# A change to a kernel

A Trainium2 kernel in raw Bass. Each change is traced through the code before it is run; then its result is given, and at the end why.

## The inputs

From the reference program:

~~~python
D_MODEL = 1024
BATCH = 1
SEQ = 512
DEPTH = 2
D_MIX = D_MODEL
D_CONV = D_MIX // 2
CONV_WIDTH = 31
CONV_PAD = CONV_WIDTH // 2
HEAD_DIM = 64
N_Q_HEADS = (D_MIX - D_CONV) // HEAD_DIM
N_KV_HEADS = 2
GQA_GROUP = N_Q_HEADS // N_KV_HEADS
D_ATTN = N_Q_HEADS * HEAD_DIM
D_KV = N_KV_HEADS * HEAD_DIM
D_IN = 2 * D_CONV + D_ATTN + 2 * D_KV
WINDOW = 128
BLOCK = 128
D_FF = 2816
EPS = 1e-6
kernel_name = "hybrid_conformer_conv_swa_alibi_macaron"
_drawn_inputs = setup_inputs
def setup_inputs(seed: int = 0) -> dict:
    key = jax.random.key(seed)
    ks = jax.random.split(key, 24)
    f32 = jnp.float32
    def nrm(k, shape, scale):
        return jax.random.normal(k, shape, f32) * scale
    def gain(k, shape):
        return 1.0 + 0.02 * jax.random.normal(k, shape, f32)
    return {
        "x": jax.random.normal(ks[0], (BATCH, SEQ, D_MODEL), f32),
        "ffn1_norm": gain(ks[1], (DEPTH, D_MODEL)),
        "ffn1_w_gate": nrm(ks[2], (DEPTH, D_MODEL, D_FF), D_MODEL ** -0.5),
        "ffn1_w_up": nrm(ks[3], (DEPTH, D_MODEL, D_FF), D_MODEL ** -0.5),
        "ffn1_w_down": nrm(ks[4], (DEPTH, D_FF, D_MODEL), D_FF ** -0.5),
        "mix_norm": gain(ks[5], (DEPTH, D_MODEL)),
        "w_in": nrm(ks[6], (DEPTH, D_MODEL, D_IN), D_MODEL ** -0.5),
        "conv_w": nrm(ks[7], (DEPTH, CONV_WIDTH, D_CONV), CONV_WIDTH ** -0.5),
        "conv_b": nrm(ks[8], (DEPTH, D_CONV), 0.01),
        "conv_ln_g": gain(ks[9], (DEPTH, D_CONV)),
        "conv_ln_b": nrm(ks[10], (DEPTH, D_CONV), 0.01),
        "attn_sink": nrm(ks[11], (DEPTH, N_Q_HEADS), 0.5),
        "out_norm_conv": gain(ks[12], (DEPTH, D_CONV)),
        "out_norm_attn": gain(ks[13], (DEPTH, D_ATTN)),
        "w_out": nrm(ks[14], (DEPTH, D_MIX, D_MODEL), D_MIX ** -0.5),
        "ffn2_norm": gain(ks[15], (DEPTH, D_MODEL)),
        "ffn2_w_gate": nrm(ks[16], (DEPTH, D_MODEL, D_FF), D_MODEL ** -0.5),
        "ffn2_w_up": nrm(ks[17], (DEPTH, D_MODEL, D_FF), D_MODEL ** -0.5),
        "ffn2_w_down": nrm(ks[18], (DEPTH, D_FF, D_MODEL), D_FF ** -0.5),
        "final_norm": gain(ks[19], (D_MODEL,)),
    }
def setup_inputs(seed=0):
    import zlib
    import numpy as np
    out = dict(_drawn_inputs(seed))
    spreads = {}
    factors = {'ffn1_norm': 4.496,
     'conv_b': 3.895,
     'conv_ln_g': 12.707,
     'conv_ln_b': 27.69,
     'out_norm_conv': 18.704,
     'out_norm_attn': 16.702,
     'ffn2_norm': 7.03,
     'final_norm': 8.002}
    for name, (base, spread) in spreads.items():
        noise = np.random.default_rng([zlib.crc32(name.encode()), seed]).standard_normal(out[name].shape)
        drawn = base * np.exp(spread * noise) if base else spread * noise
        out[name] = __import__('jax').numpy.asarray(drawn.astype(out[name].dtype))
    for name, factor in factors.items():
        out[name] = (out[name] * factor).astype(out[name].dtype)
    return out
~~~

## The kernel

This version passes the check below. Parts that the changes do not touch are left out, as marked.

~~~python
import math
from contextlib import ExitStack
import numpy as np
import concourse.bass as bass
from concourse import mybir
P = 128
D_MODEL, SEQ, DEPTH, D_FF = 1024, 512, 2, 2816
D_CONV, CONV_WIDTH, HEAD_DIM = 512, 31, 64
N_Q_HEADS, N_KV_HEADS = 8, 2
GROUP = N_Q_HEADS // N_KV_HEADS
CONV_PAD = CONV_WIDTH // 2
EPS = 1e-6
MASKED = 1e30
ND = D_MODEL // P
NF = D_FF // P
NC = D_CONV // P
NB = SEQ // P
RING = 4
BANKS = 4
# ... lines 20 to 29 left out
STATS = ["ffn1", "mix", "mean", "var", "attn", "conv", "ffn2"]
ROOTS = [s for s in STATS if s != "mean"]
G_MIX, G_FFN2, G_NEXT = 0, 8, 16
CONV_W = 24
CONV_B = CONV_W + NC * CONV_WIDTH
LN_G, LN_B, G_CONV, G_ATTN = CONV_B + 4, CONV_B + 8, CONV_B + 12, CONV_B + 16
SINK = CONV_B + 20
N_PAR = SINK + N_Q_HEADS
# ... lines 38 to 41 left out
I32 = mybir.dt.int32
def keys_of(b):
    first = max(0, b - 1)
# ... lines 45 to 50 stand in the diff
    turns = [("scores", g, c) for g in range(AHEAD) for c in range(GROUP)]
    for g in range(2 * NB):
        for c in range(GROUP):
            turns.append(("turned", g, c))
            if g + AHEAD < 2 * NB:
# ... lines 56 to 58 left out
ATT_BANKS = 6
N_GROUPS = 2 * NB
N_UNITS = N_GROUPS * GROUP
# ... lines 62 to 68 left out
def encoder(nc, xT, first_gain, params, w_gu, w_down, w_in, w_out, out):
    with ExitStack() as ctx:
        def sb(name, shape, dt=F32, stack=ctx):
            return stack.enter_context(nc.sbuf_tensor(name, shape, dt))
        def sem(name):
            return ctx.enter_context(nc.semaphore(name))
        x = sb("x", [P, ND, SEQ])
        xs_hi = sb("xs_hi", [P, ND, SEQ], F32R)
# ... lines 77 to 81 left out
        sq = sb("sq", [P, SEQ])
        sq_sum = sb("sq_sum", [P, SEQ])
        zero = sb("zero", [P, 1])
        pool_taps = sb("pool_taps", [P, SEQ])
        std = sb("std", [P, SEQ])
        rstd = sb("rstd", [P, SEQ])
        std_token = sb("std_token", [P, NB])
        rstd_token = sb("rstd_token", [P, NB])
        dist = sb("dist", [P, 3 * P])
        ident = sb("ident", [P, P])
        ones = sb("ones", [P, P])
        q_scale = sb("q_scale", [P, NC])
        eps = sb("eps", [P, 1])
        gain0 = sb("gain0", [P, ND])
        par = sb("par", [P, N_PAR])
# ... lines 97 to 106 left out
        with ExitStack() as region:
# ... lines 108 to 117 left out
            v_hi = sb("v_hi", [P, NB, P], F32R, region)
            v_lo = sb("v_lo", [P, NB, P], F32R, region)
            y_attn = sb("y_attn", [P, NC, SEQ], F32, region)
        probs = [prob[:, i] for i in range(2)]
        probs.append(work[:].rearrange("p m n -> p (m n)")[:, 0:GROUP * 3 * P]
                     .rearrange("p (c n) -> p c n", c=GROUP))
# ... lines 124 to 129 stand in the diff
            result = sb("result", [P, ND, SEQ], F32, region)
            dist_int = sb("dist_int", [P, 3 * P], I32, region)
            dist_neg = sb("dist_neg", [P, 3 * P], F32, region)
        x_squares = result
        bank = [ctx.enter_context(nc.psum_tensor(f"bank{i}", [P, SEQ], F32)) for i in range(8)]
        att_bank, side_bank = bank[4:7] + [bank[0], bank[2], bank[3]], bank[7]
        landed = [sem(f"landed{i}") for i in range(RING)]
        gain_landed = sem("gain_landed")
        x_landed = [sem(f"x_landed{i}") for i in range(4)]
        par_landed = sem("par_landed")
        hi_made = sem("hi_made")
        split = sem("split")
# ... lines 142 to 148 left out
        x_made = sem("x_made")
        x_half = sem("x_half")
        x_hi_made = sem("x_hi_made")
# ... lines 152 to 154 left out
        spread = sem("spread")
        rstd_copied = sem("rstd_copied")
        squared = sem("squared")
        sq_added = sem("sq_added")
        stat_made = sem("stat_made")
        std_made = sem("std_made")
        rstd_made = sem("rstd_made")
# ... lines 162 to 190 left out
        y_split = sem("y_split")
        y_squared = sem("y_squared")
        centred = sem("centred")
# ... lines 194 to 200 stand in the diff
        def turn_no(l, n):
            return l * LAYER_TURNS + n
        def stat_no(l, name):
            return l * len(STATS) + STATS.index(name)
        def root_no(l, name):
            return l * len(ROOTS) + ROOTS.index(name)
        def prep_no(l, which):
            return l * 3 + which
# ... lines 209 to 212 left out
        FFNS = [(0, 0, 0, 0, "ffn1"), (FFN_SLOTS + MIX_SLOTS, FFN_TURNS + MIX_TURNS, NF, 2, "ffn2")]
        MIX_S, MIX_T = FFN_SLOTS, FFN_TURNS
        stat_bank = {"attn": side_bank, "mean": att_bank[0], "var": att_bank[1], "conv": att_bank[2]}
        block = ctx.enter_context(nc.Block())
        @block.sync
        def _(sp):
            def load(l, n, r, src, width):
                sp.wait_ge(split, slot_no(l, n) + 1)
                sp.dma_start(stage[:, r, 0:width], src).then_inc(landed[r], 16)
            def ffn_loads(l, which, base):
# ... lines 223 to 226 left out
                if which == 0:
                    sp.wait_ge(x_split, prep_no(l, 0) * ND + ND)
                    sp.dma_start(par[:], params[bass.ds(l, 1)].rearrange("o p n -> p (o n)")).then_inc(par_landed, 16)
                with sp.Fori(0, ND) as m:
# ... lines 231 to 235 left out
            with sp.Fori(0, DEPTH) as l:
                ffn_loads(l, 0, 0)
                for s, (t, *half) in enumerate(IN_SLOTS):
# ... lines 239 to 241 left out
                    load(l, MIX_S + s, s % RING, src, width)
                for s in range(8):
                    src = w_out[bass.ds(l, 1), s].rearrange("o p n -> p (o n)")
# ... lines 245 to 257 stand in the diff
            nc.gpsimd.affine_select(out=ident[:], in_=ident[:], compare_op=ALU.not_equal, fill=1.0, base=0,
                                    pattern=[[-1, P]], channel_multiplier=1).then_inc(consts_p, 1)
            pool.wait_ge(consts_v, 3)
# ... lines 261 to 263 left out
            nc.gpsimd.affine_select(out=dist[:], in_=dist[:], compare_op=ALU.is_ge, fill=MASKED, base=2 * P,
                                    pattern=[[-1, 3 * P]], channel_multiplier=1).then_inc(consts_p, 1)
            def low(l, n, r):
# ... lines 267 to 278 stand in the diff
                    for j in range(4):
                        low(l, base + i * 4 + j + RING, j)
                at = base + 2 * NF
                for j in range(4):
                    low(l, at + RING + j, j)
                add_square(next_prep, 0, first=True)
                with pool.Fori(1, ND - 1) as m:
                    for j in range(4):
                        low(l, at + m * 4 + RING + j, j)
                    add_square(next_prep, m)
                if not last:
                    for j in range(4):
# ... lines 291 to 296 stand in the diff
                add_square(prep_no(l, 0), ND - 1)
                ffn_steps(l, 0, prep_no(l, 1), last=False)
                def mix_low(s):
                    low(l, MIX_S + s + RING, s % RING)
                def add_products(first, count):
                    for n in range(first, first + count):
# ... lines 303 to 308 left out
                        start = zero[:, 0:1].to_broadcast([P, SEQ])
                        nc.gpsimd.tensor_tensor(pool_taps[:], start if t == 0 else pool_taps[:], product[n % 2][:],
                                                ALU.add).then_inc(tap_added, 1)
                def normalise(g):
                    n = keys_of(g // 2)[1] * P
                    for c in range(GROUP // 2, GROUP):
                        unit = probs[g % PROBS][:, c, 0:n]
                        pool.wait_ge(exped, l * N_UNITS + g * GROUP + c + 1)
                        pool.wait_ge(r_den_made, l * N_GROUPS + g + 1)
                        nc.gpsimd.tensor_tensor(unit, unit, r_den[:, g % PROBS, c:c + 1].to_broadcast([P, n]),
                                                ALU.mult).then_inc(normed_p, 1)
# ... lines 320 to 333 left out
                for t in range(12):
                    mix_low(t)
# ... lines 336 to 338 left out
                mix_low(12)
                mix_low(13)
# ... lines 341 to 343 left out
                for g in range(N_GROUPS - 1):
                    normalise(g + 1)
                    add_products(done, P_SPREAD[11 + g])
                    done += P_SPREAD[11 + g]
                    if g == 1:
# ... lines 349 to 359 stand in the diff
                        pool.wait_ge(evicted, turn_no(l, MIX_T + OUT_A_TURN + m) + 1 + BANKS)
                        nc.gpsimd.tensor_tensor(x[:, m, :], x[:, m, :], work[:, m % BANKS, :],
                                                ALU.add).then_inc(x_half, 1)
# ... lines 363 to 373 stand in the diff
                act.wait_ge(landed[r], uses * 16 + 16)
                act.wait_ge(used, slot_no(l, n) + 1)
# ... lines 376 to 386 stand in the diff
                nc.scalar.activation(std[:], source[:], ACT.Sqrt, bias=eps[:], scale=1.0 / count).then_inc(std_made, 1)
            def ffn_steps(l, base, turns, name, last):
                root(l, name, side_bank, D_MODEL)
                with act.Fori(0, NF // 2) as i:
                    for j in range(2):
                        f = i * 2 + j
                        high(l, base + f * 2 + RING, 2 * j, uses_of(l, base // RING + 1 + i, 0))
                        act.wait_ge(evicted, turn_no(l, turns + f * 2) + 1 + BANKS)
                        nc.scalar.activation(work[:, 2 * j, :], work[:, 2 * j, :], ACT.Silu).then_inc(silu_made, 1)
                        high(l, base + f * 2 + 1 + RING, 2 * j + 1, uses_of(l, base // RING + 1 + i, 0))
                at = base + 2 * NF
                def down(m):
                    for j in range(4):
                        high(l, at + m * 4 + RING + j, j, uses_of(l, at // RING + 1 + m, 0))
                with act.Fori(0, ND - 1) as m:
                    down(m)
                if not last:
                    down(ND - 1)
            act.dma_start(gain0[:], first_gain).then_inc(gain_landed, 16)
            for i in range(4):
# ... lines 407 to 417 stand in the diff
                ffn_steps(l, 0, 0, "ffn1", last=False)
                def mix_high(s):
                    high(l, MIX_S + s + RING, s % RING, uses_of(l, (MIX_S + s) // RING + 1, 0))
                def tile_ready(t):
                    act.wait_ge(evicted, turn_no(l, MIX_T + t) + 1 + BANKS)
                def gate_tanh(t):
                    tile_ready(t)
                    nc.scalar.activation(work[:, t % BANKS, :], work[:, t % BANKS, :], ACT.Tanh,
                                         scale=0.5).then_inc(tanh_made, 1)
                def exp_scores(g, c):
# ... lines 428 to 431 left out
                    nc.scalar.activation(unit, unit, ACT.Exp, bias=neg_max[:, g % PROBS, c:c + 1], scale=-1.0,
                                         accum_out=p_sum[:, g % PROBS, c:c + 1]).then_inc(exped, 1)
                def exp_sink(g):
                    act.wait_ge(sink_ready, l * N_GROUPS + g + 1)
                    nc.scalar.activation(sink_exp[:, g % PROBS, :], sink_arg[:, g % PROBS, :], ACT.Exp).then_inc(sink_exped, 1)
                def normalise(g):
                    act.wait_ge(r_den_made, l * N_GROUPS + g + 1)
                    act.wait_ge(exped, l * N_UNITS + g * GROUP + GROUP)
                    for c in range(GROUP // 2):
                        unit = probs[g % PROBS][:, c, 0:keys_of(g // 2)[1] * P]
                        nc.scalar.activation(unit, unit, ACT.Copy, scale=r_den[:, g % PROBS, c:c + 1]).then_inc(normed_a, 1)
                def products(first, count):
                    for n in range(first, first + count):
# ... lines 445 to 449 left out
                        nc.scalar.activation(product[n % 2][:], glu[:, c, t:t + SEQ], ACT.Copy,
                                             scale=par[:, at:at + 1]).then_inc(tap_product, 1)
                def turned_high(g, c):
                    n = keys_of(g // 2)[1]
                    act.wait_ge(turned, l * N_UNITS + g * GROUP + c + 1)
                    if g >= 2 and c == 0:
                        act.wait_ge(o_made, l * N_GROUPS + g - 1)
                    src = att_bank[ATT["turned", g, c] % ATT_BANKS][:, 0:n * P].rearrange("p (k q) -> p k q", q=P)
                    nc.scalar.activation(pt_hi[:, g % 2, 0:n, c, :], src, ACT.Copy).then_inc(pt_hi_made, 1)
                root(l, "mix", side_bank, D_MODEL)
                done = 0
                for t in range(12):
# ... lines 462 to 465 left out
                    elif name == "k":
                        tile_ready(t)
                        nc.scalar.activation(k_hi[:], work[:, t % BANKS, :], ACT.Copy).then_inc(qk_hi, 1)
                    elif name[0] == "q":
                        c = int(name[1])
                        tile_ready(t)
                        nc.scalar.activation(q_hi[:, c, :], work[:, t % BANKS, :], ACT.Copy).then_inc(qk_hi, 1)
                        if c == 0:
                            act.wait_ge(v_turned, l + 1)
                            nc.scalar.activation(v_hi[:].rearrange("p b d -> p (b d)"), side_bank[:],
                                                 ACT.Copy).then_inc(v_hi_made, 1)
# ... lines 477 to 495 left out
                for g in range(N_GROUPS):
                    p = P_SPREAD[11 + g] if g + 1 < N_GROUPS else 0
                    for c in range(GROUP):
                        turned_high(g, c)
                        if c and g + AHEAD < N_GROUPS:
                            exp_scores(g + AHEAD, c - 1)
                        elif c == 0 and g and g + 1 < N_GROUPS:
                            exp_scores(g + 1, GROUP - 1)
                            exp_sink(g + 1)
                        if c == 2 and g + 1 < N_GROUPS:
                            normalise(g + 1)
# ... lines 507 to 516 stand in the diff
                    nc.scalar.activation(std_token[:], source[:, 0:NB], ACT.Sqrt, bias=eps[:],
                                         scale=1.0 / D_CONV).then_inc(std_made, 1)
                def square_channels(c):
                    act.wait_ge(centred, l * NC + c + 1)
                    nc.scalar.activation(channel_squares[:, c, :], y_conv[:, c, :], ACT.Square).then_inc(y_squared, 1)
                def high_attention(c):
                    nc.scalar.activation(xs_hi[:, c, :], y_attn[:, c, :], ACT.Copy,
                                         scale=par[:, G_ATTN + c:G_ATTN + c + 1]).then_inc(y_hi_made, 1)
                square_channels(0)
                square_channels(1)
                act.wait_ge(o_evicted, l * N_GROUPS + N_GROUPS)
                high_attention(0)
                high_attention(1)
                square_channels(2)
                high_attention(2)
                high_attention(3)
# ... lines 533 to 539 stand in the diff
                    act.wait_ge(ln_scaled, l * NC + c + 1)
                    nc.scalar.activation(y_conv[:, c, :], y_conv[:, c, :], ACT.Silu,
                                         bias=par[:, LN_B + c:LN_B + c + 1],
                                         scale=par[:, LN_G + c:LN_G + c + 1]).then_inc(ln_silu, 1)
                    act.wait_ge(ln_silu, l * NC + c + 1)
                    nc.scalar.activation(y_hi[:, c, :], y_conv[:, c, :], ACT.Copy,
                                         scale=par[:, G_CONV + c:G_CONV + c + 1]).then_inc(y_hi_made, 1)
                mix_high(17)
                for c in range(NC):
                    nc.scalar.activation(squares[:, c, :], y_conv[:, c, :], ACT.Square).then_inc(y_squared, 1)
# ... lines 550 to 562 stand in the diff
            dve.sem_inc(rstd_made, 1)
            nc.vector.memset(ones[:], 1.0).then_inc(consts_v, 1)
            dve.wait_ge(consts_p, 1)
            nc.vector.tensor_copy(dist[:], dist_int[:]).then_inc(consts_v, 1)
            dve.wait_ge(consts_v, 2)
            nc.vector.tensor_scalar(dist_neg[:], dist[:], -1.0, None, ALU.mult)
            nc.vector.memset(eps[:], EPS)
# ... lines 570 to 577 left out
            def split_x(prep, m, gain, gain_at):
                dve.wait_ge(x_hi_made, prep * ND + m + 1)
# ... lines 580 to 582 left out
            def recip(l, name, to=rstd):
                dve.wait_ge(std_made, root_no(l, name) + 1)
                nc.vector.reciprocal(to[:], std[:]).then_inc(rstd_made, 1)
            def rstd_ready(l, name):
                dve.wait_ge(rstd_made, root_no(l, name) + 2)
            def tile_summed(l, slot):
                dve.wait_ge(used, slot_no(l, slot) + 1 + RING)
            def scale_tile(b, w, inc=1):
                nc.vector.tensor_tensor(work[:, w, :], bank[b][:], rstd[:], ALU.mult).then_inc(evicted, inc)
            def own(l, turn):
                dve.wait_ge(evicted, turn_no(l, turn) + 1 + BANKS)
            def ffn_steps(l, base, turns, h_base, prep, name, gain_at):
                recip(l, name)
                with dve.Fori(0, NF // 2) as i:
                    rstd_ready(l, name)
                    for j in range(2):
# ... lines 599 to 605 left out
                        nc.vector.tensor_tensor(work[:, 2 * j + 1, :], work[:, 2 * j, :], work[:, 2 * j + 1, :],
                                                ALU.mult).then_inc(h_made, 1)
                        dve.wait_ge(h_made, h_no + 1)
                        nc.vector.tensor_scalar(chunk(h_hi, f), work[:, 2 * j + 1, :], 1.0, None,
                                                ALU.mult).then_inc(h_hi_made, 1)
# ... lines 611 to 613 left out
                with dve.Fori(0, ND // 4) as i:
                    dve.wait_ge(par_landed, l * 16 + 16)
                    for j in range(4):
                        m = i * 4 + j
                        tile_summed(l, base + 2 * NF + m * 4 + 3)
                        nc.vector.scalar_tensor_tensor(chunk(x, m), bank[j][:], 0.5, chunk(x, m), ALU.mult,
                                                       ALU.add).then_inc(evicted, 1)
                        own(l, turns + 2 * NF + m)
                        high_x(m, par, gain_at)
                        split_x(prep, m, par, gain_at)
                        dve.wait_ge(sq_added, prep * ND + m)
                        nc.vector.tensor_tensor(sq[:], chunk(x, m), chunk(x, m), ALU.mult).then_inc(squared, 1)
            def high_x(m, gain, gain_at):
                nc.vector.tensor_scalar(chunk(xs_hi, m), chunk(x, m), column(gain, gain_at + m), None,
                                        ALU.mult).then_inc(x_hi_made, 1)
            dve.wait_ge(gain_landed, 16)
            for m in range(ND):
                if m % 2 == 0:
# ... lines 632 to 637 stand in the diff
                    dve.wait_ge(sq_added, m)
                nc.vector.tensor_tensor(sq_sum[:], x_squares[:, 0, :] if m == 1 else sq_sum[:], x_squares[:, m, :],
                                        ALU.add).then_inc(sq_added, 2 if m == 1 else 1)
            with dve.Fori(0, DEPTH) as l:
                ffn_steps(l, 0, 0, 0, prep_no(l, 1), "ffn1", G_MIX)
# ... lines 643 to 646 left out
                def tile(t, inc=1):
                    in_summed(t)
                    if IN_TILES[t][0] == "a":
                        nc.vector.scalar_tensor_tensor(work[:, t % BANKS, :], bank[t % BANKS][:], 0.5, rstd[:],
                                                       ALU.mult, ALU.mult).then_inc(evicted, inc)
# ... lines 652 to 658 left out
                def gate(c):
# ... lines 660 to 662 left out
                    nc.vector.scalar_tensor_tensor(glu[:, c, CONV_PAD:CONV_PAD + SEQ], work[:, tg % BANKS, :], 1.0,
                                                   work[:, ta % BANKS, :], ALU.add, ALU.mult).then_inc(glu_made, 1)
                def taps(first, count):
                    for n in range(first, first + count):
# ... lines 667 to 681 left out
                        elif t == 1:
                            nc.vector.tensor_scalar(into, h, w, None, ALU.mult).then_inc(tapped, 1)
                        else:
                            nc.vector.scalar_tensor_tensor(into, h, w, into, ALU.mult, ALU.add).then_inc(tapped, 1)
# ... lines 686 to 695 left out
                def bias_scores(g, c, first_tap, n_taps):
                    b, kv = divmod(g, 2)
                    first, n = keys_of(b)
# ... lines 699 to 719 left out
                def denominators(g):
                    dve.wait_ge(sink_exped, l * N_GROUPS + g + 1)
# ... lines 722 to 724 left out
                    dve.wait_ge(den_made, l * N_GROUPS + g + 1)
                    nc.vector.reciprocal(r_den[:, g % PROBS, :], den[:, g % PROBS, :]).then_inc(r_den_made, 1)
# ... lines 727 to 732 left out
                def evict_o(g):
                    b, kv = divmod(g, 2)
                    rows = slice(HEAD_DIM * kv, HEAD_DIM * (kv + 1))
                    dve.wait_ge(o_made, l * N_GROUPS + g + 1)
                    nc.vector.tensor_copy(y_attn[rows, :, b * P:(b + 1) * P],
                                          side_bank[rows, :].rearrange("p (c q) -> p c q", q=P)).then_inc(o_evicted, 1)
                nc.vector.memset(glu[:, :, 0:CONV_PAD], 0.0).then_inc(padded, 1)
                nc.vector.memset(glu[:, :, CONV_PAD + SEQ:], 0.0).then_inc(padded, 1)
                nc.vector.tensor_scalar(neg_sink[:], par[:, SINK:SINK + N_Q_HEADS], -1.0, None,
                                        ALU.mult).then_inc(neg_sink_made, 1)
# ... lines 743 to 750 left out
                for t in range(2, 12):
                    name = IN_TILES[t]
                    if name[0] == "q":
                        c = int(name[1])
                        in_summed(t)
                        nc.vector.scalar_tensor_tensor(work[:, t % BANKS, :], bank[t % BANKS][:], q_scale[:, c:c + 1],
                                                       rstd[:], ALU.mult, ALU.mult).then_inc(evicted, 1)
# ... lines 758 to 804 left out
                def token_recip(name):
                    dve.wait_ge(std_made, root_no(l, name) + 1)
                    nc.vector.reciprocal(rstd_token[:], std_token[:]).then_inc(rstd_made, 1)
                def take_rstd(n, name):
                    dve.wait_ge(spread, l * 3 + 2 + n)
                    nc.vector.tensor_copy(rstd[:], stat_bank[name][:]).then_inc(rstd_copied, 1)
                    dve.wait_ge(rstd_copied, l * 2 + n + 1)
# ... lines 812 to 816 left out
                def centre(c):
                    nc.vector.scalar_tensor_tensor(y_conv[:, c, :], stat_bank["mean"][:], -1.0 / D_CONV,
                                                   y_conv[:, c, :], ALU.mult, ALU.add).then_inc(centred, 1)
# ... lines 820 to 824 left out
                def scale_channels(c):
                    dve.wait_ge(y_squared, l * 3 * NC + c + 1)
                    nc.vector.tensor_tensor(y_conv[:, c, :], y_conv[:, c, :], stat_bank["var"][:],
                                            ALU.mult).then_inc(ln_scaled, 1)
                dve.wait_ge(stat_made, stat_no(l, "mean") + 1)
# ... lines 830 to 839 left out
                dve.wait_ge(spread, l * 3 + 1)
# ... lines 841 to 859 left out
                for m in range(ND):
# ... lines 861 to 865 left out
                    nc.vector.tensor_tensor(x[:, m, :], x[:, m, :], work[:, m % BANKS, :],
                                            ALU.add).then_inc(x_made, 1)
                    if m:
                        dve.wait_ge(x_made, l * ND + m)
                        split_x(prep_no(l, 2), m - 1, par, G_FFN2)
# ... lines 871 to 881 stand in the diff
            def triple(to, wh, wl, mh, ml, first, last):
                nc.tensor.matmul(to, wh, mh, start=first, stop=False)
                nc.tensor.matmul(to, wh, ml, start=False, stop=False)
                return nc.tensor.matmul(to, wl, mh, start=False, stop=last)
# ... lines 886 to 888 left out
            def take(l, n):
                pe.wait_ge(split, slot_no(l, n) + 1 + RING)
            def open_bank(l, turn):
                pe.wait_ge(evicted, turn_no(l, turn) + 1)
# ... lines 893 to 898 stand in the diff
                if first == 0:
                    open_bank(l, turn)
                for k in range(first, end):
                    if prep is not None:
                        pe.wait_ge(x_split, prep * ND + k + 1)
                    last = triple(bank[b][:], *weights(r, k - first), xs_hi[:, k, :], xs_lo[:, k, :], k == 0,
                                  k == ND - 1)
                last.then_inc(used, 1)
            def ffn_steps(l, base, turns, h_base, prep, name):
                for j in range(4):
                    model_tile(l, base + j, j, turns + j, j, prep if j == 0 else None)
# ... lines 910 to 914 left out
                with pe.Fori(0, ND // 4) as i:
                    for j in range(4):
# ... lines 917 to 919 left out
                        for s, count in enumerate(DOWN):
                            take(l, base + 2 * NF + (i * 4 + j) * 4 + s)
                            pe.wait_ge(h_split, l * 2 * NF + h_base + f + count)
                            for k in range(count):
                                last = triple(bank[j][:], *weights(s, k), h_hi[:, f, :], h_lo[:, f, :], f == 0,
                                              f == NF - 1)
                                f += 1
                            last.then_inc(used, 1)
            pe.wait_ge(consts_v, 1)
            pe.wait_ge(consts_p, 3)
            with pe.Fori(0, DEPTH) as l:
                ffn_steps(l, 0, 0, 0, prep_no(l, 0), "ffn1")
# ... lines 932 to 936 left out
                def scores(g, c):
                    b, kv = divmod(g, 2)
                    first, n = keys_of(b)
# ... lines 940 to 942 left out
                    to = att_bank[k % ATT_BANKS][:, 0:n * P]
# ... lines 944 to 951 left out
                def turn_weights(g, c):
# ... lines 953 to 955 left out
                    pe.wait_ge(normed_a if c < half else normed_p, (l * N_GROUPS + g) * half + c % half + 1)
                    pe.wait_ge(att_freed, l * len(ATT) + k - ATT_BANKS + 1)
                    for i in range(n):
                        last = nc.tensor.transpose(att_bank[k % ATT_BANKS][:, i * P:(i + 1) * P],
                                                   probs[g % PROBS][:, c, i * P:(i + 1) * P], ident[:])
                    last.then_inc(turned, 1)
                def weigh_values(g):
                    first, n = keys_of(g // 2)
                    pe.wait_ge(att_freed, l * len(ATT) + ATT["turned", g, GROUP - 1] + 1)
                    if g:
                        pe.wait_ge(o_evicted, l * N_GROUPS + g)
                    for i in range(n):
                        mh = pt_hi[:, g % 2, i, :, :].rearrange("p c q -> p (c q)")
                        ml = pt_lo[:, g % 2, i, :, :].rearrange("p c q -> p (c q)")
                        last = triple(side_bank[:], v_hi[:, first + i, :], v_lo[:, first + i, :], mh, ml, i == 0,
                                      i == n - 1)
                    last.then_inc(o_made, 1)
                def out_tiles(first_slot, first_turn, hi, lo, done, between):
                    for m in range(ND):
# ... lines 975 to 978 left out
                        for c in range(NC):
                            if m == 0:
                                pe.wait_ge(y_split, l * 2 * NC + done + c + 1)
                            last = triple(bank[m % BANKS][:], *weights(s % RING, 4 * (m % 2) + c),
                                          hi[:, c, :], lo[:, c, :], c == 0, c == NC - 1)
                            if c == NC - 1:
                                last.then_inc(used if m % 2 else half_used, 1)
                            if (m, c) in between:
# ... lines 987 to 1003 stand in the diff
                    in_tile(t)
                pe.wait_ge(evicted, turn_no(l, MIX_T + IN_TILES.index("v")) + 1 + BANKS)
                pe.wait_ge(std_made, root_no(l, "mix") + 1)
                for b in range(NB):
                    last = nc.tensor.transpose(side_bank[:, b * P:(b + 1) * P],
                                               work[:, IN_TILES.index("v") % BANKS, b * P:(b + 1) * P], ident[:])
                last.then_inc(v_turned, 1)
# ... lines 1011 to 1025 left out
                for g in range(N_GROUPS):
                    for c in range(GROUP):
                        turn_weights(g, c)
                        if g + AHEAD < N_GROUPS:
# ... lines 1030 to 1033 left out
                nc.tensor.matmul(stat_bank["mean"][:], ones[:], channel_sum[:], start=True,
                                 stop=True).then_inc(stat_made, 1)
                weigh_values(N_GROUPS - 1)
                out_tiles(16, OUT_A_TURN, xs_hi, xs_lo, 0,
# ... lines 1038 to 1040 left out
                           (2, 3): lambda: spread_factors(1, "attn")})
                out_tiles(20, OUT_C_TURN, y_hi, y_lo, NC,
                          {(0, 1): lambda: token_statistic(2, "conv", squares),
# ... lines 1044 to 1050 stand in the diff
    *lead, k, n = w.shape
    w = w.reshape(*lead, k // P, P, n // n_out, n_out)
    d = len(lead)
# ... lines 1054 to 1059 left out
def kernel(**inputs):
# ... lines 1061 to 1064 left out
    conv_w = a["conv_w"].transpose(0, 2, 1).reshape(DEPTH, NC, P, CONV_WIDTH).transpose(0, 2, 1, 3)
# ... lines 1066 to 1073 left out
        both = np.stack([tiles_of(a[f"{ffn}_w_gate"], P), tiles_of(a[f"{ffn}_w_up"], P)], axis=2)
# ... lines 1075 to 1102 left out
~~~

## The check

Each version is built for the chip and then run in the instruction-level simulator with its race detector on. The run must end, and the outputs must be finite and agree with the reference within bounds. A version can fail by a data race, a semaphore race, a deadlock, NaN or inf, wrong values, a read of memory that it has not written, or a refusal by the build. The simulator fills memory that was never written with NaN and refuses most reads of bytes that still belong to an earlier tile.

## Change 1, to the kernel above

~~~diff
--- before.py
+++ after.py
@@ -45,6 +45,7 @@
     return first, min(NB, b + 2) - first
 def slope(kv, c):
     return 2.0 ** (-8.0 * (kv * GROUP + c + 1) / N_Q_HEADS)
+FINAL_SPLIT = 5
 AHEAD = 2
 PROBS = AHEAD + 1
 def attention_turns():
@@ -124,6 +125,7 @@
         channel_squares = work
         squares = prob[:].rearrange("p a c n -> p (a c n)")[:, 0:NC * SEQ].rearrange("p (c n) -> p c n", c=NC)
         product = [sq, sq_sum]
+        x_square = [sq, pool_taps]
         channel_sum = rstd
         y_hi, y_lo = q_hi, q_lo
         with ExitStack() as region:
@@ -194,7 +196,9 @@
         ln_scaled = sem("ln_scaled")
         ln_silu = sem("ln_silu")
         neg_sink_made = sem("neg_sink_made")
-        result_made = sem("result_made")
+        gained = sem("gained")
+        result_v = sem("result_v")
+        result_p = sem("result_p")
         stored = sem("stored")
         def slot_no(l, n):
             return l * LAYER_SLOTS + n
@@ -245,13 +249,16 @@
                     load(l, MIX_S + 16 + s, s % RING, src, 8 * P)
                 ffn_loads(l, 1, FFN_SLOTS + MIX_SLOTS)
             out_v = out.rearrange("(k p) n -> p k n", p=P)
-            for m in range(ND):
-                sp.wait_ge(result_made, m + 1)
+            for m in [0, 1, FINAL_SPLIT, 2, 3, FINAL_SPLIT + 1, 4, FINAL_SPLIT + 2]:
+                if m < FINAL_SPLIT:
+                    sp.wait_ge(result_v, m + 1)
+                else:
+                    sp.wait_ge(result_p, m - FINAL_SPLIT + 1)
                 sp.dma_start(out_v[:, m, :], result[:, m, :]).then_inc(stored, 16)
             sp.wait_ge(stored, 16 * ND)
         @block.gpsimd
         def _(pool):
-            pool.sem_inc(split, RING)
+            pool.sem_inc(split, 1)
             nc.gpsimd.iota(dist_int[:], pattern=[[-1, 3 * P]], base=P, channel_multiplier=1).then_inc(consts_p, 1)
             nc.gpsimd.memset(ident[:], 0.0).then_inc(consts_p, 1)
             pool.wait_ge(consts_p, 2)
@@ -267,12 +274,12 @@
                 pool.wait_ge(hi_made, slot_no(l, n) + 1)
                 nc.gpsimd.tensor_tensor(w_lo[:, r, :], stage[:, r, :], w_hi[:, r, :].bitcast(F32),
                                         ALU.subtract).then_inc(split, 1)
-            def add_square(prep, m, first=False):
+            def add_square(prep, m, first=False, of=sq):
                 pool.wait_ge(squared, prep * ND + m + 1)
                 if not first:
                     pool.wait_ge(sq_added, prep * ND + m)
                 start = zero[:, 0:1].to_broadcast([P, SEQ])
-                nc.gpsimd.tensor_tensor(sq_sum[:], start if first else sq_sum[:], sq[:],
+                nc.gpsimd.tensor_tensor(sq_sum[:], start if first else sq_sum[:], of[:],
                                         ALU.add).then_inc(sq_added, 1)
             def ffn_steps(l, base, next_prep, last):
                 with pool.Fori(0, NF // 2) as i:
@@ -291,6 +298,8 @@
                         low(l, at + ND * 4 + j, j)
                     add_square(next_prep, ND - 1)
             pool.wait_ge(small_made, 1)
+            pool.wait_ge(x_landed[1], 16)
+            pool.sem_inc(split, RING - 1)
             with pool.Fori(0, DEPTH) as l:
                 for j in range(RING):
                     low(l, j, j)
@@ -349,11 +358,11 @@
                         add_channel(1)
                     elif g == 4:
                         add_channel(2)
-                mix_low(14)
                 add_channel(3)
-                mix_low(15)
                 add_squares(0, channel_squares)
                 add_squares(1, squares)
+                mix_low(14)
+                mix_low(15)
                 for s in range(4):
                     low(l, MIX_S + 16 + s + RING, s % RING)
                     for m in (2 * s, 2 * s + 1):
@@ -363,11 +372,15 @@
                     if s == 1:
                         add_squares(2, squares)
                 for s in range(4):
+                    for m in (2 * s, 2 * s + 1):
+                        add_square(prep_no(l, 2), m, first=m == 0, of=x_square[m % 2])
                     low(l, MIX_S + 20 + s + RING, s % RING)
-                    for m in (2 * s, 2 * s + 1):
-                        add_square(prep_no(l, 2), m, first=m == 0)
                 ffn_steps(l, FFN_SLOTS + MIX_SLOTS, prep_no(l, 3), last=True)
             add_square(prep_no(DEPTH, 0), ND - 1)
+            pool.wait_ge(rstd_copied, DEPTH * 2 + 1)
+            for m in range(FINAL_SPLIT, ND):
+                pool.wait_ge(gained, m + 1)
+                nc.gpsimd.tensor_tensor(result[:, m, :], result[:, m, :], rstd[:], ALU.mult).then_inc(result_p, 1)
         @block.scalar
         def _(act):
             def high(l, n, r, uses):
@@ -376,11 +389,6 @@
                 nc.scalar.activation(w_hi[:, r, :], stage[:, r, :], ACT.Copy).then_inc(hi_made, 1)
             def uses_of(l, n, r):
                 return l * (LAYER_SLOTS // RING) + n
-            def prepare(prep, m, gain, gain_at):
-                nc.scalar.activation(xs_hi[:, m, :], x[:, m, :], ACT.Copy,
-                                     scale=gain[:, gain_at + m:gain_at + m + 1]).then_inc(x_hi_made, 1)
-                act.wait_ge(sq_added, prep * ND + m)
-                nc.scalar.activation(sq[:], x[:, m, :], ACT.Square).then_inc(squared, 1)
             def root(l, name, source, count):
                 act.wait_ge(stat_made, stat_no(l, name) + 1)
                 act.wait_ge(rstd_made, root_no(l, name) + 1)
@@ -407,11 +415,6 @@
                 act.dma_start(x[:, 2 * i:2 * i + 2, :],
                               xT.rearrange("(k p) n -> p k n", p=P)[:, 2 * i:2 * i + 2, :]).then_inc(x_landed[i], 16)
             act.wait_ge(small_made, 1)
-            for m in range(ND):
-                if m % 2 == 0:
-                    act.wait_ge(x_landed[m // 2], 16)
-                to = x_squares[:, m, :] if m < ND - 1 else sq[:]
-                nc.scalar.activation(to, x[:, m, :], ACT.Square).then_inc(squared, 1)
             with act.Fori(0, DEPTH) as l:
                 for j in range(RING):
                     high(l, j, j, uses_of(l, 0, 0))
@@ -507,10 +510,6 @@
                         elif p:
                             products(done, 1)
                             done += 1
-                        if (g, c) == (N_GROUPS - 2, 3):
-                            mix_high(14)
-                        elif (g, c) == (N_GROUPS - 1, 1):
-                            mix_high(15)
                 def token_root(name, source):
                     act.wait_ge(stat_made, stat_no(l, name) + 1)
                     act.wait_ge(rstd_made, root_no(l, name) + 1)
@@ -533,7 +532,9 @@
                 square_channels(3)
                 for c in range(NC):
                     nc.scalar.activation(squares[:, c, :], y_attn[:, c, :], ACT.Square).then_inc(y_squared, 1)
+                mix_high(14)
                 token_root("var", stat_bank["var"])
+                mix_high(15)
                 mix_high(16)
                 token_root("attn", stat_bank["attn"])
                 for c in range(NC):
@@ -550,13 +551,20 @@
                 mix_high(18)
                 token_root("conv", stat_bank["conv"])
                 mix_high(19)
-                for s in range(20, 24):
-                    mix_high(s)
-                    for m in (2 * (s - 20), 2 * (s - 20) + 1):
-                        act.wait_ge(x_made, l * ND + m + 1)
-                        prepare(prep_no(l, 2), m, par, G_FFN2)
+                for m in range(ND):
+                    act.wait_ge(x_made, l * ND + m + 1)
+                    nc.scalar.activation(xs_hi[:, m, :], x[:, m, :], ACT.Copy,
+                                         scale=par[:, G_FFN2 + m:G_FFN2 + m + 1]).then_inc(x_hi_made, 1)
+                    act.wait_ge(sq_added, prep_no(l, 2) * ND + max(m - 1, 0))
+                    nc.scalar.activation(x_square[m % 2][:], x[:, m, :], ACT.Square).then_inc(squared, 1)
+                    if m % 2:
+                        mix_high(20 + m // 2)
                 ffn_steps(l, FFN_SLOTS + MIX_SLOTS, FFN_TURNS + MIX_TURNS, "ffn2", last=True)
-            root(DEPTH, "ffn1", side_bank, D_MODEL)
+            act.wait_ge(stat_made, stat_no(DEPTH, "ffn1") + 1)
+            nc.scalar.activation(std_token[:], side_bank[:, 0:NB], ACT.Sqrt, bias=eps[:],
+                                 scale=1.0 / D_MODEL).then_inc(std_made, 1)
+            act.wait_ge(spread, DEPTH * 3 + 1)
+            nc.scalar.activation(rstd[:], side_bank[:], ACT.Copy).then_inc(rstd_copied, 1)
         @block.vector
         def _(dve):
             dve.sem_inc(evicted, BANKS)
@@ -632,6 +640,9 @@
                     dve.wait_ge(x_landed[m // 2], 16)
                 high_x(m, gain0, 0)
                 split_x(0, m, gain0, 0)
+            for m in range(ND):
+                to = x_squares[:, m, :] if m < ND - 1 else sq[:]
+                nc.vector.tensor_tensor(to, x[:, m, :], x[:, m, :], ALU.mult).then_inc(squared, 1)
             for m in range(1, ND - 1):
                 dve.wait_ge(squared, m + 1)
                 if m > 1:
@@ -871,11 +882,15 @@
                 dve.wait_ge(x_made, l * ND + ND)
                 split_x(prep_no(l, 2), ND - 1, par, G_FFN2)
                 ffn_steps(l, FFN_SLOTS + MIX_SLOTS, FFN_TURNS + MIX_TURNS, NF, prep_no(l, 3), "ffn2", G_NEXT)
-            recip(DEPTH, "ffn1")
-            rstd_ready(DEPTH, "ffn1")
             for m in range(ND):
-                nc.vector.scalar_tensor_tensor(result[:, m, :], x[:, m, :], par[:, G_NEXT + m:G_NEXT + m + 1],
-                                               rstd[:], ALU.mult, ALU.mult).then_inc(result_made, 1)
+                nc.vector.tensor_scalar(result[:, m, :], x[:, m, :], par[:, G_NEXT + m:G_NEXT + m + 1], None,
+                                        ALU.mult).then_inc(gained, 1)
+            dve.wait_ge(std_made, root_no(DEPTH, "ffn1") + 1)
+            nc.vector.reciprocal(rstd_token[:], std_token[:]).then_inc(rstd_made, 1)
+            dve.wait_ge(spread, DEPTH * 3 + 1)
+            for m in range(FINAL_SPLIT):
+                dve.wait_ge(gained, m + 1)
+                nc.vector.tensor_tensor(result[:, m, :], result[:, m, :], side_bank[:], ALU.mult).then_inc(result_v, 1)
         @block.tensor
         def _(pe):
             pe.sem_inc(used, RING)
@@ -893,6 +908,16 @@
             def statistic(l, name):
                 pe.wait_ge(sq_added, l * 3 * ND + {"ffn1": ND, "mix": 2 * ND, "ffn2": 3 * ND}[name])
                 nc.tensor.matmul(side_bank[:], ones[:], sq_sum[:], start=True, stop=True).then_inc(stat_made, 1)
+            def sum_tokens(to, of):
+                for b in range(NB):
+                    last = nc.tensor.matmul(to[:, b:b + 1], of[:, b * P:(b + 1) * P], ones[:, 0:1],
+                                            start=True, stop=True)
+                last.then_inc(stat_made, 1)
+            def spread_tokens(to):
+                for b in range(NB):
+                    last = nc.tensor.matmul(to[:, b * P:(b + 1) * P], rstd_token[:, b:b + 1].to_broadcast([P, P]),
+                                            ident[:], start=True, stop=True)
+                last.then_inc(spread, 1)
             def model_tile(l, n, r, turn, b, prep=None, part=(0, ND)):
                 first, end = part
                 take(l, n)
@@ -987,17 +1012,10 @@
                                 between[m, c]()
                 def token_statistic(n, name, of):
                     pe.wait_ge(squares_added, (l * 3 + n + 1) * (NC - 1))
-                    for b in range(NB):
-                        last = nc.tensor.matmul(stat_bank[name][:, b:b + 1], of[:, 0, b * P:(b + 1) * P],
-                                                ones[:, 0:1], start=True, stop=True)
-                    last.then_inc(stat_made, 1)
+                    sum_tokens(stat_bank[name], of[:, 0, :])
                 def spread_factors(n, name):
                     pe.wait_ge(rstd_made, root_no(l, name) + 2)
-                    for b in range(NB):
-                        last = nc.tensor.matmul(stat_bank[name][:, b * P:(b + 1) * P],
-                                                rstd_token[:, b:b + 1].to_broadcast([P, P]), ident[:],
-                                                start=True, stop=True)
-                    last.then_inc(spread, 1)
+                    spread_tokens(stat_bank[name])
                 in_tile(0)
                 statistic(l, "mix")
                 for t in range(1, 9):
@@ -1044,7 +1062,9 @@
                            (1, 1): lambda: spread_factors(2, "conv")})
                 ffn_steps(l, FFN_SLOTS + MIX_SLOTS, FFN_TURNS + MIX_TURNS, NF, prep_no(l, 2), "ffn2")
             pe.wait_ge(sq_added, (DEPTH * 3 + 1) * ND)
-            nc.tensor.matmul(side_bank[:], ones[:], sq_sum[:], start=True, stop=True).then_inc(stat_made, 1)
+            sum_tokens(side_bank, sq_sum[:])
+            pe.wait_ge(rstd_made, root_no(DEPTH, "ffn1") + 2)
+            spread_tokens(side_bank)
 def by_partition(v):
     return v.reshape(v.shape[0], -1, P).transpose(0, 2, 1)
 def tiles_of(w, n_out):
~~~

### Trace

1. The hunks, in order.
- `FINAL_SPLIT = 5`: chunks 0-4 go to DVE, 5-7 to GpSimd.
- `x_square = [sq, pool_taps]`.
- `result_made` gives way to `gained`, `result_v`, `result_p`.
- SP stores in the order 0,1,5,2,3,6,4,7; GpSimd opens with `sem_inc(split, 1)`.
- `add_square` takes `of`.
- GpSimd waits `x_landed[1]`, then `sem_inc(split, RING - 1)`.
- GpSimd `mix_low(14)`, `mix_low(15)` move after `add_squares(1, squares)`.
- GpSimd `add_square` goes before `low`; new tail multiplies `result` by `rstd`.
- ACT `prepare` and the opening squares are removed.
- ACT `mix_high(14)`, `mix_high(15)` move to either side of `token_root("var")`.
- ACT ffn2 preparation is rewritten; the tail does Sqrt of `side_bank[:, 0:NB]`, then copies `side_bank` to `rstd`.
- DVE does the opening squares; its tail reads `side_bank`.
- PE: `sum_tokens`, `spread_tokens` are factored out and used on `side_bank` (bank 7) at the end.

2. The `split` prologue. SP's load n waits `split >= n + 1`. At first `split` = 1, so only load 0 passes. Loads 1-3 pass at 4, after `x_landed[1]`, which ACT's DMA raises with no wait before it. Could a `low` increment stand in for the +3? GpSimd issues `sem_inc(split, 3)` before its loop, whose `low(0, 0, 0)` waits on `hi_made`, so values run 1, 4, 5. PE's `take(0, 0)` needs 5, which is `low` of slot 0. The counts are unchanged.

3. Opening squares on DVE. The removed ACT block carried the `x_landed` waits; DVE's own loop has `dve.wait_ge(x_landed[m // 2], 16)` for all four halves before the new loop. `squared` reaches 8 from DVE, and `dve.wait_ge(squared, m + 1)` covers the same-engine read of `x_squares[:, m, :]`. GpSimd's `add_square(0, 7)` waits `squared >= 8` and `sq_added >= 7`: DVE gives 2 at m=1 and 1 each for m=2..6, total 7. ACT's next square comes far later, behind `sq_added`, so the increments do not mix. `x_squares` shares a region with `dist_int`, `dist_neg` under separate names, no overlap.

4. `x_square` in the ffn2 preparation, base B = `prep_no(l, 2) * ND` = 16 for l=0. m=0 writes `sq` after `sq_added >= 16`; m=1 writes `pool_taps` after `sq_added >= 16`; m=2 rewrites `sq` after 17, the add of m=0; m=3 rewrites `pool_taps` after 18; m=7 after 22, the add of m=5. Each overwrite follows the add that read the buffer. GpSimd waits `squared >= B + m + 1` before each read. Is `pool_taps` still in use at m=1? Its last reader lies in lines left out; the wait `x_made >= 2` follows the conv output projection, which consumes the convolution, so the chain probably covers it. In layer 1, the first `pool_taps` write on GpSimd comes after its own `add_square` m=7 and after ffn1's `sq_added` waits.

5. Cycle check for step 4. GpSimd s=0 needs `squared` 17, 18, then `low(20 + RING)` needs ACT's `mix_high(20)`, issued after m=1. ACT m=2 needs `sq_added` 17, given before that `low`. `mix_high(20)` needs `used` for mix slot 20, from PE's `out_tiles(20, ...)`, whose slots 20-23 were prepared by `mix_high(16..19)` and GpSimd's matching `low` calls earlier. No cycle.

6. Moved `mix_high(14/15)` and `mix_low(14/15)`. These prepare mix slots 18 and 19 (s + RING), taken by `out_tiles(16, ...)` at m=4 and m=6. ACT's order stays 13, 14, 15, 16, so `hi_made` counts keep their meaning. `token_root("var")` needs PE's token statistic inside `out_tiles(16, ...)`; the position is in lines left out, but the printed last entry is `(2, 3)`, within slots 16 and 17. `mix_high(14)` needs `used` of slot 14 only. GpSimd's `add_squares(0)` and `(1)` need ACT's squares, all issued before `mix_high(14)`. `spread_factors(1, "attn")` at (2,3) needs `token_root("attn")`, behind `mix_high(16)`, which needs `used` of slot 16, raised at m=1. That closes without slot 18.

7. Tail counts, DEPTH = 2. `sq_added` target 56; `stat_no(2, "ffn1") + 1` = 15; `root_no(2, "ffn1")` = 12, so DVE waits `std_made >= 13` and PE waits `rstd_made >= 14` (1 at start, 12 in the layers, 1 new). `spread` is 6 after the layers, 7 after the tail. `rstd_copied` is 4, then 5 from ACT's copy, matching `DEPTH * 2 + 1`. `spread_tokens` overwrites `side_bank[:, 0:4]` after ACT's Sqrt through `std_made` → reciprocal → `rstd_made`. The dropped wait `rstd_made` before Sqrt: DVE's last read of `std_token` precedes ffn2 and so `sq_added` 56. The four `start=True` matmuls write disjoint columns and none accumulates. GpSimd reads only SBUF (`result`, `rstd`). SP waits `result_v` 1,2,3,4,5 and `result_p` 1,2,3, each after the chunk's last write.

8. Who touches bank 7 once `spread` reaches 7? ACT:
`act.wait_ge(spread, DEPTH * 3 + 1)` then `nc.scalar.activation(rstd[:], side_bank[:], ACT.Copy).then_inc(rstd_copied, 1)`.
DVE:
`dve.wait_ge(spread, DEPTH * 3 + 1)`, then for m=0..4 `dve.wait_ge(gained, m + 1)` and `tensor_tensor(result[:, m, :], result[:, m, :], side_bank[:], ALU.mult)`.
Does any line order the two? `gained` is DVE's own, raised before the reciprocal, so already 8. Only GpSimd waits on `rstd_copied >= 5`; DVE does not. ACT waits on nothing from DVE after `spread`. Both engines are released by the same increment and both read all 128 partitions and 512 columns of bank 7, every quadrant.

9. Are two reads harmless? The Trainium skill, "PSUM — Partial Sum Buffer", states that two different engines on one bank and quadrant at once raise a collision error, a ScalarE read against a VectorE read included, and that colliding readers get wrong data. So this pair is a bank conflict on the chip, and new: before the change the tail had ACT's `root` alone on `side_bank`, with DVE reading SBUF `rstd`. Whether the detector flags a read against a read, the Trainium skill does not say. The code before has a nearby pattern: `v_hi` is copied from `side_bank` by ACT, and `turned_high` reads attention banks, while the `v_lo` and `pt_lo` makers sit in lines left out and, by the pattern of `low` and `split_x`, wait on the high part. They give no evidence of tolerated concurrent reads.

10. Weighing. Steps 2-7 close on printed waits, with the last reader of `pool_taps` unseen. Step 8 leaves two engines unordered on bank 7 on every schedule. The forecast is a PSUM bank conflict between ACT's copy into `rstd` and DVE's first multiply for m=0, at the end of the run; a pass remains possible if only pairs with a write are checked.

Verdict before the run: it fails with a data race (chance of passing: 30 in 100).

### Result

The version failed with a data race.

~~~text
PsumBankConflict: PSUM bank conflict (core 0): DVE READ(bank7) and the earlier Activation READ(bank7) both use PSUM bank 7, partitions 0-31, and nothing orders them: the earlier instruction is Activation instruction #823 and engine DVE is only synchronized with Activation instructions through #822.
Prior Instruction I-2667 : ACT Activation wait:S[spread]>=7 out=[dt.float32@rstd_set:[[512, 128], [1, 512]]] in=[dt.float32@bank7_set:[[512, 128], [1, 512]], 0, 1, 0] func=ActivationFunctionType.Copy  update:S[rstd_copied]++1
Current Instruction I-4412 : DVE TensorTensor wait:S[gained]>=1 out=[dt.float32@result_set:[[4096, 128], [1, 512]]] in=[dt.float32@result_set:[[4096, 128], [1, 512]], dt.float32@bank7_set:[[512, 128], [1, 512]]] op=AluOpType.mult  update:S[result_v]++1
~~~

## Trying a fix

Step 8 found this. The message's spread>=7 copy is ACT's read of bank7 into rstd, instruction #823; its gained>=1 TensorTensor is DVE's multiply for m=0. DVE is ordered only through #822. The repair must make DVE wait for rstd_copied 5, which only that copy raises.

~~~diff
--- before.py
+++ after.py
@@ -889,4 +889,5 @@
             nc.vector.reciprocal(rstd_token[:], std_token[:]).then_inc(rstd_made, 1)
             dve.wait_ge(spread, DEPTH * 3 + 1)
+            dve.wait_ge(rstd_copied, DEPTH * 2 + 1)
             for m in range(FINAL_SPLIT):
                 dve.wait_ge(gained, m + 1)
~~~

The layers leave rstd_copied at 4 and ACT's copy raises it to 5, so every DVE multiply from side_bank follows that read. ACT's copy needs only spread 7, whose chain runs through the reciprocal that DVE issues before the new wait; no cycle appears. GpSimd already waits for the same count and reads only SBUF. The remaining risk is a fault hidden behind this one in the last stores or in the values; it looks small. Chance of passing: 93 in 100.

The patched version passed the check.

The pass confirms that waiting for `rstd_copied` at 5 closes the fault without exposing another in the simulator; the patched version was not run on a chip. The patch cures the fault: DVE's multiplies start after ACT's read ends. It gives up only the overlap of those two reads, which was the fault, and keeps the split tail. The try's "must" is too strong: an ACT wait for `result_v` at `FINAL_SPLIT` before its copy would also order the two reads, though that was not run. No hunk of the change was tested alone.

## Why change 1 failed

The deciding rule stands in the message and in the Trainium skill, "PSUM — Partial Sum Buffer": two engines may not use one bank and quadrant at once, and a read against a read counts. By that page a chip is harmed too when the reads overlap: the run ends with a collision error and the readers mostly get wrong data. Before the change, DVE's final multiplies read `rstd` in SBUF, so ACT's `root` alone read `side_bank` in the tail.

The trace in hindsight. The forecast was right. Step 8 decided it, and step 9 supplied the rule. The counts 7, 5, 13, 14, 15 and 56 recount correctly. The result settles the doubt of steps 9 and 10: the detector flags a read against a read. Steps 4, 6 and 9 rested partly on left-out lines: the last reader of `pool_taps`, the position of the "var" statistic, and the makers of `v_lo` and `pt_lo`. The patched version leaves `x_square` and the moved `mix_high(14)`, `mix_high(15)` untouched and passes, so the simulator does not object to them. The trace named no second fault.

To carry over. When a change lets a second engine read or write a PSUM bank and quadrant, check that semaphore waits order the two accesses, directly or through other engines. A shared wait on the producer does not order two readers, and two reads of one bank and quadrant collide when they overlap.
